# A change to a kernel

A Trainium2 kernel in raw Bass. Each change is traced through the code before it is run; then its result is given, and at the end why.

## The inputs

From the reference program:

~~~python
D_MODEL = 1024
BATCH = 1
SEQ = 256
DEPTH = 1
DEC_BATCH = 1
DEC_SEQ = 1024
PAST_LEN = 512
GRID_W = 64
HEAD_DIM = 64
ATTN_SCALE = HEAD_DIM ** -0.5
EPS = 1e-6
NA_HEADS = 8
NA_WIDTH = NA_HEADS * HEAD_DIM
NA_KH = 8
NA_KW = 16
NA_QCB = 16
NA_KCB = 32
NA_NCB = GRID_W // NA_QCB
WA_Q_HEADS = 8
WA_KV_HEADS = 2
WA_GROUP = WA_Q_HEADS // WA_KV_HEADS
WA_WIDTH = WA_Q_HEADS * HEAD_DIM
WA_KV_WIDTH = WA_KV_HEADS * HEAD_DIM
WINDOW = 128
WA_BLOCK = 128
ROPE_HALF = HEAD_DIM // 2
ROPE_BASE = 10000.0
IN_SPLITS = (NA_WIDTH, NA_WIDTH, NA_WIDTH, NA_WIDTH,
             WA_WIDTH, WA_KV_WIDTH, WA_KV_WIDTH, WA_WIDTH,
             D_MODEL, D_MODEL)
D_IN = 4 * NA_WIDTH + 2 * WA_WIDTH + 2 * WA_KV_WIDTH + 2 * D_MODEL
kernel_name = "hybrid_natten_swa_diffusion_step"
_drawn_inputs = setup_inputs
def setup_inputs(seed: int = 0) -> dict:
    key = jax.random.key(seed)
    ks = jax.random.split(key, 20)
    f32 = jnp.float32
    nrm = lambda k, shp, s: jax.random.normal(k, shp, f32) * s
    return {
        "x_prompt": nrm(ks[0], (BATCH, SEQ, D_MODEL), 1.0),
        "x_sample": nrm(ks[1], (DEC_BATCH, DEC_SEQ, D_MODEL), 1.0),
        "cache_a_k": nrm(ks[2], (DEC_BATCH, DEPTH, PAST_LEN, NA_HEADS, HEAD_DIM), 1.0),
        "cache_a_v": nrm(ks[3], (DEC_BATCH, DEPTH, PAST_LEN, NA_HEADS, HEAD_DIM), 1.0),
        "cache_b_k": nrm(ks[4], (DEC_BATCH, DEPTH, PAST_LEN, WA_KV_HEADS, HEAD_DIM), 1.0),
        "cache_b_v": nrm(ks[5], (DEC_BATCH, DEPTH, PAST_LEN, WA_KV_HEADS, HEAD_DIM), 1.0),
        "c": nrm(ks[6], (DEC_BATCH, D_MODEL), 1.0),
        "c_ctx": nrm(ks[7], (D_MODEL,), 1.0),
        "w_ada": nrm(ks[8], (DEPTH, D_MODEL, 3 * D_MODEL), D_MODEL ** -0.5),
        "b_ada": nrm(ks[9], (DEPTH, 3 * D_MODEL), 0.02),
        "w_in": nrm(ks[10], (DEPTH, D_MODEL, D_IN), D_MODEL ** -0.5),
        "rpb_a": nrm(ks[11], (DEPTH, NA_HEADS, 2 * NA_KH - 1, 2 * NA_KW - 1), 0.1),
        "sink_b": nrm(ks[12], (DEPTH, WA_Q_HEADS), 0.5),
        "w_br_a": nrm(ks[13], (DEPTH, NA_WIDTH, D_MODEL), NA_WIDTH ** -0.5),
        "w_br_b": nrm(ks[14], (DEPTH, WA_WIDTH, D_MODEL), WA_WIDTH ** -0.5),
        "w_out": nrm(ks[15], (DEPTH, D_MODEL, D_MODEL), D_MODEL ** -0.5),
        "final_norm_g": 1.0 + nrm(ks[16], (D_MODEL,), 0.02),
    }
def setup_inputs(seed=0):
    import zlib
    import numpy as np
    out = dict(_drawn_inputs(seed))
    spreads = {}
    factors = {'cache_a_k': 3.364,
     'cache_a_v': 3.015,
     'cache_b_k': 3.808,
     'cache_b_v': 3.406,
     'rpb_a': 64.0,
     'sink_b': 28.856,
     'final_norm_g': 8.197}
    for name, (base, spread) in spreads.items():
        noise = np.random.default_rng([zlib.crc32(name.encode()), seed]).standard_normal(out[name].shape)
        drawn = base * np.exp(spread * noise) if base else spread * noise
        out[name] = __import__('jax').numpy.asarray(drawn.astype(out[name].dtype))
    for name, factor in factors.items():
        out[name] = (out[name] * factor).astype(out[name].dtype)
    return out
~~~

## The kernel

This version passes the check below. Parts that the changes do not touch are left out, as marked.

~~~python
from contextlib import ExitStack
import numpy as np
import concourse.bass as bass
from concourse import mybir
F32 = mybir.dt.float32
F32R = mybir.dt.float32r
ALU = mybir.AluOpType
ACT = mybir.ActivationFunctionType
AX = mybir.AxisListType
P = 128
D = 1024
KD = D // P
LAT, PROMPT = 1024, 256
TOK = LAT + PROMPT
PAST = 512
HD = 64
GRID_W = 64
ROWS = LAT // GRID_W
NA_HEADS, NA_KH, NA_KW = 8, 8, 16
# ... lines 20 to 32 left out
VH = 10
GROUPS = [(0, 512), (512, 512), (1024, 256)]
GATE_BLOCKS = 24
GPP = 3
UNITS = [(0, 0, 512), (0, 512, 384), (0, 896, 384), (1, 0, 384), (1, 384, 384), (1, 768, 512),
         (2, 0, 384), (2, 384, 384), (2, 768, 256), (2, 1024, 256)]
NU = len(UNITS)
ENDS = [3, 6, 10]
# ... lines 41 to 45 left out
def split_mm(eng, out, lhs, rhs, n_k):
    for k in range(n_k):
        for i, (a, b) in enumerate(((0, 0), (0, 1), (1, 0))):
            mm = eng.matmul(out, lhs(a, k), rhs(b, k), start=(k == 0 and i == 0), stop=(k == n_k - 1 and i == 2))
    return mm
def front(nc, io, block, left, right, right_later, ident, scol, hm, wv, wkb, wt, wraw, craw, w_in, w_hi, w_lo):
    def sem(name):
        return nc.alloc_semaphore(name=name)
    ccol, bcol, modf, ss, rms, rstd, epsc = left["ccol"], left["bcol"], left["modf"], left["ss"], left["rms"], left["rstd"], left["epsc"]
    x1, x2, h32, pick = left["x1"], left["x2"], left["h32"], left["pick"]
    wada, x0 = right["wada"], right["x0"]
    cos, sin, raw, swp, rot = (right_later[n] for n in ("cos", "sin", "raw", "swp", "rot"))
    kst, vst, vout, kout, gw = (right_later[n] for n in ("kst", "vst", "vout", "kout", "gw"))
    mod_ps, t_ps, k_ps, v_ps = (right_later[n] for n in ("mod_ps", "t_ps", "k_ps", "v_ps"))
    junk = left["junk"]
    scl = left["scl"]
    modrow = h32[0:4, :, :]
# ... lines 63 to 84 stand in the diff
    sq_done, rms_done, rstd_done, xn_done, xt_done = (
        sem(n) for n in ("sq_done", "rms_done", "rstd_done", "xn_done", "xt_done"))
    h_done, hi_done, lo_done, wv_hi, wv_lo, wk_hi, wk_lo = (
        sem(n) for n in ("h_done", "hi_done", "lo_done", "wv_hi", "wv_lo", "wk_hi", "wk_lo"))
    k_mm, k_raw, k_swp, k_cos, k_sin, k_rot, k_hi, k_lo, k_copy = (
        sem(n) for n in ("k_mm", "k_raw", "k_swp", "k_cos", "k_sin", "k_rot", "k_hi", "k_lo", "k_copy"))
    mm_done, v_hi, v_lo, v_copy, out_done = (sem(n) for n in ("v_mm", "v_hi", "v_lo", "v_copy", "out_done"))
    v_out = [sem(f"v_out{i}") for i in range(4)]
# ... lines 93 to 99 stand in the diff
    def ring_wait(eng, n):
        eng.wait_ge(ring_in[n % RING], 16 * (n // RING + 1))
    def released(eng, n):
        half, k = n // KD, n % KD
        if (half, k) in SPLIT:
            eng.wait_ge(mod_lo, SPLIT.index((half, k)) + 1)
# ... lines 106 to 112 stand in the diff
    def values_split(n, part):
        k0, nk = VK[n % 3]
        return wv[:, part, k0:k0 + nk, (n // 3) * HW:(n // 3 + 1) * HW]
    def wgate(kg):
        return (gw, craw)[kg % 2]
    def tokens(g):
        return XG[g][0] * P, XG[g][1] * P
    @block.sync
    def _(sp):
        def load_x(g):
# ... lines 123 to 128 stand in the diff
                released(sp, n - RING)
            sp.dma_start(ring(n), io["w_ada"][k * P:(k + 1) * P, half * D:(half + 1) * D]).then_inc(ring_in[n % RING], 16)
        def load_keys():
            released(sp, KEYS - RING)
            sp.dma_start(ring(KEYS), io["w_kb"]).then_inc(ring_in[KEYS % RING], 16)
        def load_v(m):
            n = VALUES + m
            released(sp, n - RING)
            k0, nk = VK[m % 3]
            sp.dma_start(values_raw(m), io["w_v"][:, k0:k0 + nk, (m // 3) * HW:(m // 3 + 1) * HW]
                         ).then_inc(ring_in[n % RING], 16)
        def load_gate(kg):
            if kg >= 2:
                sp.wait_ge(g_acc, 2 * (kg - 1))
            sp.dma_start(wgate(kg)[:, :], io["w_ada"][kg * P:(kg + 1) * P, 2 * D:3 * D]).then_inc(wg_in[kg % 2], 16)
# ... lines 144 to 148 left out
        def store_v(u):
            t, n = UNITS_V[u]
            if t >= 8:
                e = t - 8
                sp.wait_ge(v_copy, 2 * e + n + 1)
                if n == 0:
                    sp.dma_start(io["new_av"][e * P:(e + 1) * P, 0:HW], vout[:, e, 0:HW]).then_inc(out_done, 16)
                else:
                    sp.dma_start(io["new_av"][e * P:(e + 1) * P, HW:], vout[:, e, HW:8 * HD]).then_inc(out_done, 16)
                    sp.dma_start(io["new_bv"][e * P:(e + 1) * P, :], vout[:, e, 8 * HD:]).then_inc(out_done, 16)
            sp.wait_ge(v_lo, u + 1)
            sp.dma_start(io["v_d"][t * P:(t + 1) * P, n * 2 * HW:(n + 1) * 2 * HW],
                         vst[:, u % 4, :, :].rearrange("p h c -> p (h c)").bitcast(F32)).then_inc(v_out[u % 4], 16)
        sp.dma_start(ccol[:, :, :], io["c_col"]).then_inc(small_in, 16)
        sp.dma_start(bcol[:, :], io["b_col"]).then_inc(small_in, 16)
        for k in range(4):
            load_ada(0, k)
# ... lines 166 to 189 stand in the diff
            load_gate(kg)
            store_v(GATE_AT + kg - 2)
        sp.wait_ge(lo_done, len(CHUNK))
        load_tile(0)
# ... lines 194 to 199 left out
        store_v(GATE_AT + 7)
        load_tile(2)
        for u in range(16, 2 * TT):
            store_v(u)
# ... lines 204 to 210 stand in the diff
                                     ).then_inc(out_done, 16)
        sp.wait_ge(g_row, 2)
        sp.dma_start(io["gate_d"], grow).then_inc(out_done, 16)
    @block.gpsimd
    def _(pool):
        pool.memset(scol[:, :, 2:4], 0.0).then_inc(const_set, 1)
        pool.memset(epsc[:, :], EPS).then_inc(const_set, 1)
        pool.memset(pick[:, :], 0.0).then_inc(const_set, 1)
        pool.wait_ge(const_set, 3)
        pool.memset(pick[:, 0:1], 1.0).then_inc(const_set, 1)
        pool.memset(pick[:, 3:4], 1.0).then_inc(const_set, 1)
    @block.tensor
# ... lines 223 to 243 stand in the diff
            if half == 1:
                pe.wait_ge(mod_ready, 2)
            for b in range(KD):
                if b % 4 == 0:
                    pe.wait_ge(mod_row, 2 * half + b // 4 + 1)
                blk = half * KD + b
                mm = pe.transpose(mod_ps[:, 4 * blk:4 * blk + 4], modrow[:, b // 4, (b % 4) * P:(b % 4 + 1) * P],
                                  ident[0:4, 0:4])
            mm.then_inc(mod_col, 1)
        def transposed(i):
            g, k = CHUNK[i]
            pe.wait_ge(xn_done, XG[g][0] + XG[g][1])
            if i >= 2:
                pe.wait_ge(h_done, i - 1)
            for t in range(XG[g][1]):
                mm = pe.transpose(t_ps[:, i % 2, t * P:(t + 1) * P], x(g)[:, t, k * P:(k + 1) * P], ident[:, :])
            mm.then_inc(xt_done, 1)
        def keys_chunk(g, k):
            t0, n = tokens(g)
            pe.wait_ge(lo_done, g * KD + k + 1)
            for i, (a, b) in enumerate(((0, 0), (0, 1), (1, 0))):
                mm = pe.matmul(k_ps[:, 0:n], wkb[:, a, k * P:(k + 1) * P], hm[:, b, k, t0:t0 + n],
                               start=(k == 0 and i == 0), stop=(k == KD - 1 and i == 2))
            if k == KD - 1:
# ... lines 268 to 285 stand in the diff
                     lambda b, k: wv[:, b, k, n * HW:(n + 1) * HW], KD).then_inc(mm_done, 1)
        def gate_sum():
            pe.wait_ge(g_acc, 2 * KD)
            pe.wait_ge(const_set, 5)
            pe.wait_ge(h_done, len(CHUNK))
            for c in range(2):
                for s in range(2):
                    mm = pe.matmul(t_ps[0:2, c, :], pick[:, 2 * s:2 * s + 2], gacc[:, s, c * 512:(c + 1) * 512],
                                   start=(s == 0), stop=(s == 1))
            mm.then_inc(g_mm, 1)
        pe.wait_ge(scl_done, 2)
        pe.wait_ge(const_set, 1)
        for half, k in MODS:
            if (half, k) == (1, 5):
                pe.wait_ge(ident_in, 16)
# ... lines 301 to 338 stand in the diff
        def square(g, t):
            n = XG[g][0] + t
            if t == 0:
                act.wait_ge(x_in[g], 16)
            if n > 0 and g > 0:
                act.wait_ge(sq_done, n)
            act.activation(x1[:, t, :] if g == 0 else junk[:, :], x(g)[:, t, :], ACT.Square, accum_out=ss[:, n:n + 1]).then_inc(sq_done, 1)
        def root(g):
            t0, n = XG[g]
            act.wait_ge(sq_done, t0 + n)
            act.activation(rms[:, t0:t0 + n], ss[:, t0:t0 + n], ACT.Sqrt, bias=epsc[:, 0:1], scale=1.0 / D
                           ).then_inc(rms_done, 1)
        def values_high(m):
            ring_wait(act, VALUES + m)
# ... lines 353 to 359 stand in the diff
            act.activation(h32[:, i % 2, 0:n], t_ps[:, i % 2, 0:n], ACT.Identity,
                           bias=modf[:, k, stream:stream + 1], scale=modf[:, KD + k, stream:stream + 1]
                           ).then_inc(h_done, 1)
        def keys(g):
# ... lines 364 to 375 stand in the diff
            if u >= 4:
                act.wait_ge(v_out[u % 4], (u // 4) * 16)
            if t >= 8:
                act.activation(vout[:, t - 8, n * HW:(n + 1) * HW], v_ps[:, u % 4, 0:HW], ACT.Copy).then_inc(v_copy, 1)
            act.activation(vst[:, u % 4, :, 0:HD], v_ps[:, u % 4, 0:HW].rearrange("p (h c) -> p h c", c=HD), ACT.Copy
                           ).then_inc(v_hi, 1)
            if u in TILE_AT:
                i = TILE_AT.index(u)
                act.wait_ge(w_in, 16 * (i + 1))
                if i == 2:
                    act.wait_ge(g_mm, 1)
                act.activation(wt[:, TILE_SLOT[i], 0, :], wraw[:, :], ACT.Copy, scale=KEY_SCALE if i == 2 else 1.0
                               ).then_inc(w_hi, 1)
# ... lines 389 to 441 stand in the diff
    def _(dve):
        def normalise(g):
            t0, n = XG[g]
            dve.wait_ge(rms_done, g + 1)
# ... lines 446 to 453 stand in the diff
            half, k = SPLIT[j]
# ... lines 455 to 460 stand in the diff
                              ).then_inc(wv_lo, 1)
        def parts(i):
            g, k = CHUNK[i]
            t0, n = tokens(g)
            dve.wait_ge(h_done, i + 1)
            dve.tensor_copy(hm[:, 0, k, t0:t0 + n], h32[:, i % 2, 0:n]).then_inc(hi_done, 1)
            dve.wait_ge(hi_done, i + 1)
            dve.tensor_tensor(hm[:, 1, k, t0:t0 + n], h32[:, i % 2, 0:n], hm[:, 0, k, t0:t0 + n].bitcast(F32),
                              ALU.subtract).then_inc(lo_done, 1)
# ... lines 470 to 484 stand in the diff
            dve.tensor_copy(kst[:, 0, t0:t0 + n], rot[:, 0:n]).then_inc(k_hi, 1)
            dve.wait_ge(k_hi, g + 1)
            dve.tensor_tensor(kst[:, 1, t0:t0 + n], rot[:, 0:n], kst[:, 0, t0:t0 + n].bitcast(F32), ALU.subtract
                              ).then_inc(k_lo, 1)
        def value(u):
            dve.wait_ge(v_hi, u + 1)
            dve.tensor_tensor(vst[:, u % 4, :, HD:], v_ps[:, u % 4, 0:HW].rearrange("p (h c) -> p h c", c=HD),
                              vst[:, u % 4, :, 0:HD].bitcast(F32), ALU.subtract).then_inc(v_lo, 1)
            if u in TILE_AT:
                i = TILE_AT.index(u)
                dve.wait_ge(w_hi, i + 1)
                dve.scalar_tensor_tensor(out=wt[:, TILE_SLOT[i], 1, :], in0=wraw[:, :],
                                         scalar=KEY_SCALE if i == 2 else 1.0,
                                         in1=wt[:, TILE_SLOT[i], 0, :].bitcast(F32), op0=ALU.mult, op1=ALU.subtract
                                         ).then_inc(w_lo, 1)
            if GATE_AT <= u < GATE_AT + KD:
                gate_product(u - GATE_AT)
        def gate_product(kg):
# ... lines 503 to 509 stand in the diff
                    dve.wait_ge(g_acc, 2 * (kg - 1) + s + 1)
                    dve.scalar_tensor_tensor(out=gacc[:, s, :], in0=wgate(kg)[:, :], scalar=scol[:, kg, s:s + 1],
                                             in1=gacc[:, s, :], op0=ALU.mult, op1=ALU.add).then_inc(g_acc, 1)
        mods = mod_ps[:, 0:8 * KD].rearrange("p (b s) -> p b s", s=4)
        bias = bcol[:, :].rearrange("p (b o) -> p b o", o=1)
        dve.wait_ge(silu_done, 1)
# ... lines 516 to 536 stand in the diff
                          ).then_inc(mod_ready, 1)
        dve.wait_ge(mod_ready, 1)
        dve.tensor_tensor(modf[:, 0:KD, :], modf[:, 0:KD, :], mods[:, 0:KD, 2:4], ALU.add).then_inc(mod_ready, 1)
# ... lines 540 to 576 stand in the diff
        dve.wait_ge(g_mm, 1)
        for c in range(2):
            dve.tensor_tensor(grow[:, c * 512:(c + 1) * 512], t_ps[0:2, c, :], brow[c], ALU.add).then_inc(g_row, 1)
        value(19)
    return [(v_out[i], 16 * 2 * TT // 4) for i in range(4)] + [(out_done, 192)], v_lo
SWAP16 = [(i + 16) % 32 for i in range(32)]
def pairs(nc, io, block, hm, ident, wt, wraw, craw, w_in, w_hi, w_lo, tiles, own, counts, earlier_stage, branch, f=None):
    A = branch == "a"
    def sem(name):
        return nc.alloc_semaphore(name=f"{name}_{branch}")
# ... lines 587 to 593 left out
    if A:
        comb = own["comb"]
        kout = otmp[:, 0:PROMPT]
    else:
        band, raw, swp, rot, cos, sin = (own[n] for n in ("band", "raw", "swp", "rot", "cos", "sin"))
# ... lines 599 to 609 left out
    NG = PROJ * 3
# ... lines 611 to 766 left out
        for done, count in stored:
# ... lines 768 to 773 left out
    def _(pe):
        def body(p, last):
            pb = p + base
            pe.wait_ge(exp_done, pb * 2 * STEPS)
            def project(n):
                i, g, bank = PROJECTED[n]
                t0, tn = GROUPS[g]
# ... lines 781 to 785 left out
                mm = split_mm(pe, s_ps[:, bank, 0:tn], lambda a, k: tile(i, a, k),
                              lambda b, k: hm[:, b, k, t0:t0 + tn], KD)
                mm.then_inc(proj_done, 1)
            def unit(u):
                b, t0, n = UNITS[u]
# ... lines 791 to 796 left out
                mm = split_mm(pe, d_ps[:, 0:n], lambda a, k: tile(i, a, k), lambda b, k: hm[:, b, k, t0:t0 + n], KD)
                mm.then_inc(d_done, 1)
            def score(s, t, out, rhs, head=None):
# ... lines 800 to 805 left out
                cols = lambda ap: ap[..., q0:q0 + P]
                pe.matmul(out, cols(q1[:, h, :]), rhs(h, slice(0, P)), start=True, stop=False)
                return pe.matmul(out, cols(q2[:, h, :]), rhs(h, slice(0, P)), start=False, stop=True)
            def scores(s):
# ... lines 810 to 824 left out
                for t in range(2):
                    if s == 0:
                        for head in range(2):
                            mm = score(s, t, prompt_scores(t, head), lambda h, r: kk[r, h, LAT:TOK], head)
# ... lines 829 to 831 left out
                    mm = score(s, t, near_bank(s, t), lambda h, r: kk[r, h, near])
                mm.then_inc(s_done, 1)
            def transposes(s, c):
# ... lines 835 to 839 left out
                for b, (kb, t) in enumerate(chunk_blocks(s)[c]):
                    mm = pe.transpose(t_ps[:, n % 2, b * P:(b + 1) * P], probs_block(s, t, kb), ident[:, :])
# ... lines 842 to 1070 left out
    def _(dve):
# ... lines 1072 to 1078 left out
        def body(p, last):
# ... lines 1080 to 1094 left out
            def projected(n):
# ... lines 1096 to 1123 left out
                elif A:
# ... lines 1125 to 1130 left out
                    for h in range(2):
                        r = slice(h * HD, (h + 1) * HD)
                        last = dve.tensor_tensor(by_column(kk[(1 - h) * HD:(2 - h) * HD, h, :], g), rows(bank[r, :], g),
                                                 by_column(kk[r, h, :], g).bitcast(F32), ALU.subtract)
                    last.then_inc(x_used, 1)
                else:
# ... lines 1137 to 1152 left out
                    for h in range(2):
                        r = slice(h * HD, (h + 1) * HD)
                        last = dve.tensor_tensor(q2[r, h, tok], rot[r, 0:tn], q1[r, h, tok].bitcast(F32), ALU.subtract)
# ... lines 1156 to 1203 left out
            def normalise(s):
                dve.wait_ge(exp_done, pb * 2 * STEPS + 2 * s + 2)
                if s > 0:
                    dve.wait_ge(p_done, pb * 2 * STEPS + 2 * s)
                n = 4 if s == 0 else 2
                if A:
                    dve.reciprocal(rden[:, 0:n], den[:, 0:n]).then_inc(r_done, 1)
                else:
                    dve.wait_ge(esk_done, p * 2 * STEPS + 2 * s + 2)
                    dve.tensor_tensor(den2[:, 0:n], den[:, 0:n], esk[:, 0:n], ALU.add).then_inc(den_done, 1)
                    dve.wait_ge(den_done, p * STEPS + s + 1)
                    dve.reciprocal(rden[:, 0:n], den2[:, 0:n]).then_inc(r_done, 1)
                dve.wait_ge(r_done, pb * STEPS + s + 1)
                for t in range(2):
                    if s == 0:
                        for h in range(2):
                            c = 2 * t + h
                            scaled = dve.tensor_scalar(prompt_probs(t, h), prompt_probs(t, h), rden[:, c:c + 1], None,
                                                       ALU.mult)
                        scaled.then_inc(p_done, 1)
                        continue
                    dve.tensor_scalar(probs_run(s, t), probs_run(s, t), rden[:, t:t + 1], None, ALU.mult
                                      ).then_inc(p_done, 1)
# ... lines 1227 to 1240 left out
            def add_halves(s):
# ... lines 1242 to 1246 left out
                if s == 0:
                    for h in range(2):
                        c = slice(2 * h * P, 2 * (h + 1) * P)
                        last = dve.tensor_tensor(ost[HD * h:HD * h + HD, LAT:TOK], o_ps[0:HD, c], otmp[0:HD, c], ALU.add)
# ... lines 1251 to 1257 left out
                else:
                    for t in range(2):
                        last = dve.tensor_tensor(ost[HD * t:HD * t + HD, (s - 1) * P:s * P],
# ... lines 1261 to 1300 left out
CT = 256
# ... lines 1302 to 1320 left out
    for which, d in enumerate(("gates_d", "o_d")):
# ... lines 1322 to 1336 left out
    def sem(name):
        return nc.alloc_semaphore(name=f"{name}_f")
# ... lines 1339 to 1344 left out
def finish(nc, io, block, f, counts, w_lo, o_out_a, ko_out, o_out, x_used):
    def sem(name):
        return nc.alloc_semaphore(name=f"{name}_f")
    og, oz, oz0, gt, tp, mg, x, y, gate, gain = (
        f[n] for n in ("og", "oz", "oz0", "gt", "tp", "mg", "x", "y", "gate", "gain"))
    ss, rms, rstd, epsc = (f[n] for n in ("ss", "rms", "rstd", "epsc"))
# ... lines 1351 to 1353 left out
    s_done, m_done, exp_done, c_split, lo_done, o_done, g_done, pvb_done = (
# ... lines 1355 to 1360 left out
    x_in, y_out = [sem("x_in0"), sem("x_in1")], [sem("y_out0"), sem("y_out1")]
    gate_in, gain_in, eps_set = sem("gate_in"), sem("gain_in"), sem("eps_set")
    y_mm, gated, res, sq_done, rms_done, r_done, y_done = (
        sem(n) for n in ("y_mm", "gated", "res", "sq", "rms", "r", "y"))
# ... lines 1365 to 1373 left out
    def _(sp):
# ... lines 1375 to 1411 left out
        def body(i, first, last):
# ... lines 1413 to 1430 left out
            stream = io["gate_d"][bass.ds(i // (LAT // CT), 1), :].to_broadcast([P, D])
# ... lines 1432 to 1448 left out
    def _(act):
# ... lines 1450 to 1456 left out
        def root(i, e):
            act.wait_ge(res, i * 4 + 2 * e + 2)
            act.activation(x[:, e, :], y[:, e, :], ACT.Square, accum_out=ss[:, e:e + 1]).then_inc(sq_done, 1)
            act.wait_ge(sq_done, i * 2 + e + 1)
            act.activation(rms[:, e:e + 1], ss[:, e:e + 1], ACT.Sqrt, bias=epsc[:, 0:1], scale=1.0 / D
                           ).then_inc(rms_done, 1)
# ... lines 1463 to 1504 left out
    def _(pe):
        pe.wait_ge(exp_done, ALL * 2 * STEPS)
        def body(i, first, last):
# ... lines 1508 to 1532 left out
            def output(e, n, k):
                for q, (a, b) in enumerate(((0, 0), (0, 1), (1, 0))):
                    mm = pe.matmul(y_ps[:, e, n * 512:(n + 1) * 512], mg[:, a, k, e * P:(e + 1) * P],
# ... lines 1536 to 1555 left out
    def _(dve):
# ... lines 1557 to 1571 left out
        def body(i, first, last):
# ... lines 1573 to 1592 left out
            for e in range(2):
# ... lines 1594 to 1596 left out
                for n in range(2):
                    half = slice(n * 512, (n + 1) * 512)
                    dve.wait_ge(y_mm, i * 4 + 2 * e + n + 1)
                    dve.tensor_tensor(y[:, e, half], y_ps[:, e, half], gate[:, half], ALU.mult).then_inc(gated, 1)
                    dve.wait_ge(gated, i * 4 + 2 * e + n + 1)
                    dve.tensor_tensor(y[:, e, half], y[:, e, half], x[:, e, half], ALU.add).then_inc(res, 1)
# ... lines 1603 to 1609 left out
def build(nc, io):
    w_in, w_hi, w_lo = (nc.alloc_semaphore(name=n) for n in ("w_in", "w_hi", "w_lo"))
# ... lines 1612 to 1615 left out
    with ExitStack() as ctx:
        hm = sb(ctx, "h", [P, 2, KD, TOK], F32R)
        ident = sb(ctx, "ident_sb", [P, P])
        with ExitStack() as first:
            small = {n: sb(first, n, shape, side="right") for n, shape in (
                ("ccol", [P, KD, 2]), ("scol", [P, KD, 4]), ("bcol", [P, 2 * KD]), ("modf", [P, 2 * KD, 2]),
                ("ss", [P, 12]), ("rms", [P, 12]), ("rstd", [P, 12]), ("epsc", [P, 1]), ("pick", [P, 4]))}
            small["scl"] = sb(first, "scl", [P, KD, 4], F32R, "right")
            small["junk"] = sb(first, "junk", [P, D], mybir.dt.bfloat16, "right")
            wv = sb(first, "wv", [P, 2, KD, VH * HD], F32R, "right")
            wkb = sb(first, "wkb", [P, 2, D], F32R, "right")
            with ExitStack() as begin:
                left = dict(small, x1=sb(begin, "x1", [P, 4, D]), x2=sb(begin, "x2", [P, 2, D]),
                            h32=sb(begin, "h32", [P, 2, 512]))
                right = dict(wada=sb(begin, "wada", [P, 6, D], side="right"), x0=sb(begin, "x0", [P, 4, D], side="right"))
            wt = sb(ctx, "wt", [P, 3, 2, D], F32R)
            wraw = sb(ctx, "wraw", [P, D])
# ... lines 1633 to 1640 stand in the diff
        tiles = {n: sb(ctx, n, shape, dt) for n, shape, dt in (
            ("q1", [P, 2, TOK], F32R), ("q2", [P, 2, TOK], F32R), ("kk", [P, 2, TOK], F32R), ("kc", [P, 2, PAST], F32R),
            ("ost", [P, TOK], F32), ("otmp", [P, 4 * P], F32), ("mn", [P, 4], F32),
# ... lines 1644 to 1655 left out
        with ExitStack() as region:
            own_b = {n: sb(region, n + "_b", shape, dt) for n, shape, dt in (
                ("vw", [P, 8, 2 * HD], F32R), ("vc", [P, PAST // P, 1, 2 * HD], F32R), ("vp", [P, 2, 2 * HD], F32R),
                ("band", [P, NB], F32), ("gap0", [P, GAP0], F32), ("raw", [P, 512], F32), ("swp", [P, 512], F32),
                ("rot", [P, 512], F32), ("gap1", [P, GAP1], F32), ("cos", [P, LAT], F32), ("sin", [P, LAT], F32))}
# ... lines 1661 to 1679 left out
        own_f.update(wb=wb, wo=wo, stage=[x[:, 0, :], x[:, 1, :], wraw[:, :], craw[:, :]])
# ... lines 1681 to 1691 left out
def constants():
# ... lines 1693 to 1695 left out
    half = HD // 2
# ... lines 1697 to 1700 left out
    cos, sin = np.cos(ang).astype(np.float32), np.sin(ang).astype(np.float32)
    c["cos"] = np.tile(np.concatenate([cos, cos], 1).reshape(HD, LAT), (2, 1))
    c["sin"] = np.tile(np.concatenate([-sin, sin], 1).reshape(HD, LAT), (2, 1))
    return c
def neighbourhood():
    r, q = np.arange(P)[:, None] // CW, np.arange(P)[:, None] % CW
    kr, kc = np.arange(P)[None] // CW, np.arange(P)[None] % CW
    first = np.clip(r - NA_KH // 2, 0, ROWS - NA_KH)
# ... lines 1709 to 1717 left out
def layout(x_prompt, x_sample, cache_a_k, cache_a_v, cache_b_k, cache_b_v, c, c_ctx, w_ada, b_ada, w_in, rpb_a,
# ... lines 1719 to 1730 left out
    cols = f(w_in)[0].reshape(KD, P, -1).transpose(1, 0, 2)
# ... lines 1732 to 1755 left out
    io = {}
# ... lines 1757 to 1759 left out
        io[name] = nc.dram_tensor(name, shape, F32, kind="Internal").ap()
    for name, shape in OUTS.items():
        io[name] = nc.dram_tensor(name, shape, F32, kind="ExternalOutput").ap()
# ... lines 1763 to 1769 left out
~~~

## The check

Each version is built for the chip and then run in the instruction-level simulator with its race detector on. The run must end, and the outputs must be finite and agree with the reference within bounds. A version can fail by a data race, a semaphore race, a deadlock, NaN or inf, wrong values, a read of memory that it has not written, or a refusal by the build. The simulator fills memory that was never written with NaN and refuses most reads of bytes that still belong to an earlier tile.

## Change 1, to the kernel above

~~~diff
--- before.py
+++ after.py
@@ -63,22 +63,26 @@
     gacc = x1[:, 2:4, :]
     grow = sin[0:2, :]
     brow = [raw[0:2, :], swp[0:2, :]]
-    XG = [(0, 4), (4, 4), (8, 2)]
-    CHUNK = [(g, k) for g in range(3) for k in range(KD)]
+    XG = [(0, 2), (2, 2), (4, 4), (8, 2)]
+    NX = len(XG)
+    PROMPT_G = NX - 1
+    CHUNK = [(g, k) for g in range(NX) for k in range(KD)]
     TT = TOK // P
     HW = VH * HD // 2
     VK = [(0, 3), (3, 3), (6, 2)]
-    UNITS_V = [(t, 0) for t in range(4)] + [(t, 1) for t in range(4)] + [(t, n) for t in range(4, TT) for n in range(2)]
+    UNITS_V = [(0, 0), (1, 0), (0, 1), (1, 1)] + [(t, n) for t in range(2, TT) for n in range(2)]
     TILE_AT = [14, 16, 19]
     TILE_SLOT = [2, 0, 1]
     GATE_AT = 8
     RING = 8
     SHIFT, SCALE, KEYS, VALUES = 0, 8, 16, 17
-    MODS = [(0, k) for k in (0, 2, 1, 4, 3, 6, 5, 7)] + [(1, k) for k in (0, 2, 1, 4, 3, 5, 7, 6)]
-    SPLIT = [(0, k) for k in (1, 3, 5, 7)] + [(1, k) for k in (1, 3, 5, 6)]
-    ENDS = [7, 6]
+    MODS = [(0, k) for k in (0, 1, 2, 4, 3, 5, 6, 7)] + [(1, k) for k in (0, 1, 3, 2, 4, 5, 6, 7)]
+    SPLIT = [(0, k) for k in (1, 2, 3, 5, 6, 7)] + [(1, k) for k in (0, 1, 2, 4, 5, 6)]
+    FIRSTS, ENDS = [0, 0], [7, 7]
+    SLOTS = KD
     small_in, ident_in, const_set, table_in = (sem(n) for n in ("small_in", "ident_in", "const_set", "table_in"))
-    x_in = [sem(f"x_in{g}") for g in range(3)]
+    x_in = [sem(f"x_in{g}") for g in range(NX)]
+    x_in0b = sem("x_in0b")
     ring_in = [sem(f"ring_in{i}") for i in range(RING)]
     silu_done, scl_done, mod_hi, mod_lo, ada_used, mod_mm, mod_row, mod_col, mod_ready = (
         sem(n) for n in ("silu_done", "scl_done", "mod_hi", "mod_lo", "ada_used", "mod_mm", "mod_row", "mod_col", "mod_ready"))
@@ -93,7 +97,7 @@
     wg_in = [sem(f"wg_in{i}") for i in range(2)]
     g_acc, g_mm, g_row = (sem(n) for n in ("g_acc", "g_mm", "g_row"))
     def x(g):
-        return (x0, x1, x2)[g]
+        return (x0[:, 0:2, :], x0[:, 2:4, :], x1, x2)[g]
     def ring(n):
         s = n % RING
         return wada[:, s, :] if s < 6 else x2[:, s - 6, :]
@@ -106,7 +110,7 @@
         else:
             eng.wait_ge(ada_used, MODS.index((half, k)) - half + 1)
     def mod_part(j, part):
-        return hm[:, part, j, 0:D]
+        return hm[:, part, j % SLOTS, 0:D]
     def values_raw(n):
         k0, nk = VK[n % 3]
         return ring(VALUES + n)[:, 0:nk * HW].rearrange("p (k c) -> p k c", c=HW)
@@ -123,6 +127,9 @@
             t0, n = XG[g]
             sp.dma_start(x(g)[:, :, :], io["x"][t0 * P:(t0 + n) * P, :].rearrange("(t p) d -> p t d", p=P)
                          ).then_inc(x_in[g], 16)
+        def load_first_x():
+            for t, done in ((0, x_in[0]), (1, x_in0b)):
+                sp.dma_start(x0[:, t, :], io["x"][t * P:(t + 1) * P, :]).then_inc(done, 16)
         def load_ada(half, k):
             n = (SHIFT, SCALE)[half] + k
             if n >= RING:
@@ -166,24 +173,29 @@
         sp.dma_start(ident[:, :], io["ident"]).then_inc(ident_in, 16)
         for k in range(4, KD):
             load_ada(0, k)
-        load_x(0)
-        for k in range(KD):
+        for k in range(KD - 1):
             load_ada(1, k)
+        load_first_x()
+        load_ada(1, KD - 1)
         load_keys()
-        for m in range(6):
+        for m in range(3):
+            load_v(m)
+        load_x(1)
+        for m in range(3, 6):
             load_v(m)
         sp.wait_ge(sq_done, XG[0][1])
-        load_x(1)
+        load_x(2)
+        sp.wait_ge(wk_lo, 2)
         sp.wait_ge(wv_lo, 6)
-        load_x(2)
         sp.dma_start(cos[:, :], io["cos"]).then_inc(table_in, 16)
         sp.dma_start(sin[:, :], io["sin"]).then_inc(table_in, 16)
-        sp.wait_ge(xn_done, XG[1][0])
+        load_x(3)
+        sp.wait_ge(xn_done, XG[2][0])
         load_gate(0)
         load_gate(1)
         for u in range(GATE_AT):
             store_v(u)
-        sp.wait_ge(k_rot, 2)
+        sp.wait_ge(k_rot, PROMPT_G)
         for c in range(2):
             sp.dma_start(brow[c], io["b_gate"][:, c * 512:(c + 1) * 512].to_broadcast([2, 512])).then_inc(table_in, 16)
         for kg in range(2, 6):
@@ -204,7 +216,7 @@
             if u == 17:
                 sp.wait_ge(k_copy, 1)
                 sp.dma_start(io["new_bk"], kout[:, :]).then_inc(out_done, 16)
-                sp.wait_ge(k_lo, 3)
+                sp.wait_ge(k_lo, NX)
                 for part in range(2):
                     for kv in range(2):
                         sp.dma_start(io["kb_d"][kv, part], kst[kv * HD:(kv + 1) * HD, part, :].bitcast(F32)
@@ -223,21 +235,23 @@
     def _(pe):
         def modulation(half, k):
             n = (SHIFT, SCALE)[half] + k
-            end = k == ENDS[half]
+            end, first = k == ENDS[half], k == FIRSTS[half]
             if (half, k) in SPLIT:
                 j = SPLIT.index((half, k))
                 pe.wait_ge(mod_lo, j + 1)
                 for c in range(2):
                     for part in range(2):
                         mm = pe.matmul(v_ps[0:4, 2 * half + c, :], scl[:, k, :], mod_part(j, part)[:, c * 512:(c + 1) * 512],
-                                       start=False, stop=(end and part == 1))
+                                       start=(first and part == 0), stop=(end and part == 1))
                     if end:
                         mm.then_inc(mod_mm, 1)
             else:
                 ring_wait(pe, n)
                 for c in range(2):
                     mm = pe.matmul(v_ps[0:4, 2 * half + c, :], scol[:, k, :], ring(n)[:, c * 512:(c + 1) * 512],
-                                   start=(k == 0), stop=False)
+                                   start=first, stop=end)
+                    if end:
+                        mm.then_inc(mod_mm, 1)
             if not end:
                 mm.then_inc(ada_used, 1)
         def columns(half):
@@ -268,18 +282,16 @@
                 mm.then_inc(k_mm, 1)
         def value_unit(u):
             t, n = UNITS_V[u]
-            pe.wait_ge(lo_done, KD * (1 if t < 4 else 2 if t < 8 else 3))
-            if u == 0:
+            pe.wait_ge(lo_done, KD * ([t0 <= t < t0 + tn for t0, tn in XG].index(True) + 1))
+            if t == 0:
                 for m, (k0, nk) in enumerate(VK):
-                    pe.wait_ge(wv_lo, m + 1)
+                    pe.wait_ge(wv_lo, 3 * n + m + 1)
                     for k in range(k0, k0 + nk):
                         for i, (a, b) in enumerate(((0, 0), (0, 1), (1, 0))):
-                            mm = pe.matmul(v_ps[:, 0, 0:HW], hm[:, a, k, 0:P], wv[:, b, k, 0:HW],
+                            mm = pe.matmul(v_ps[:, u, 0:HW], hm[:, a, k, 0:P], wv[:, b, k, n * HW:(n + 1) * HW],
                                            start=(k == 0 and i == 0), stop=(k == KD - 1 and i == 2))
                 mm.then_inc(mm_done, 1)
                 return
-            if u == 4:
-                pe.wait_ge(wv_lo, 6)
             if u >= 4:
                 pe.wait_ge(v_lo, u - 3)
             split_mm(pe, v_ps[:, u % 4, 0:HW], lambda a, k: hm[:, a, k, t * P:(t + 1) * P],
@@ -301,38 +313,50 @@
                 columns(0)
             modulation(half, k)
         transposed(0)
+        transposed(1)
         columns(1)
-        transposed(1)
-        pe.wait_ge(wk_lo, 1)
         for k in range(KD):
             if k + 2 < KD:
                 transposed(k + 2)
+            if k % 4 == 0:
+                pe.wait_ge(wk_lo, k // 4 + 1)
             keys_chunk(0, k)
-        for u in range(3):
-            value_unit(u)
-        for j in range(4):
+        value_unit(0)
+        value_unit(1)
+        for j in range(2):
             transposed(KD + 2 * j)
             transposed(KD + 2 * j + 1)
-            value_unit(3 + j)
-        value_unit(7)
+            value_unit(2 + j)
         pe.wait_ge(k_raw, 1)
         for k in range(KD):
+            if k + 4 < KD:
+                transposed(KD + k + 4)
             keys_chunk(1, k)
-        for j in range(4):
-            value_unit(8 + j)
+        value_unit(4)
+        for j in range(3):
             transposed(2 * KD + 2 * j)
             transposed(2 * KD + 2 * j + 1)
-        for u in range(12, 16):
-            value_unit(u)
+            value_unit(5 + j)
+        transposed(2 * KD + 6)
+        transposed(2 * KD + 7)
         pe.wait_ge(k_raw, 2)
         for k in range(KD):
             keys_chunk(2, k)
+        for j in range(4):
+            value_unit(8 + j)
+            transposed(3 * KD + 2 * j)
+            transposed(3 * KD + 2 * j + 1)
+        for u in range(12, 16):
+            value_unit(u)
+        pe.wait_ge(k_raw, 3)
+        for k in range(KD):
+            keys_chunk(3, k)
         value_unit(16)
         value_unit(17)
         value_unit(18)
         gate_sum()
         value_unit(19)
-        pe.wait_ge(k_raw, 3)
+        pe.wait_ge(k_raw, NX)
         pe.wait_ge(g_row, 2)
     @block.scalar
     def _(act):
@@ -353,7 +377,7 @@
             act.activation(values_split(m, 0), values_raw(m), ACT.Copy).then_inc(wv_hi, 1)
         def modulate(i):
             g, k = CHUNK[i]
-            n, stream = XG[g][1] * P, int(g == 2)
+            n, stream = XG[g][1] * P, int(g == PROMPT_G)
             act.wait_ge(xt_done, i + 1)
             if i >= 2:
                 act.wait_ge(lo_done, i - 1)
@@ -364,12 +388,12 @@
             n = tokens(g)[1]
             act.wait_ge(k_mm, g + 1)
             if g == 0:
-                act.wait_ge(wv_lo, 6)
-            if g == 1:
-                act.wait_ge(k_swp, 1)
-            if g == 2:
-                act.wait_ge(k_lo, 2)
-            act.activation((rot if g == 2 else raw)[:, 0:n], k_ps[:, 0:n], ACT.Copy).then_inc(k_raw, 1)
+                act.wait_ge(wv_lo, 3)
+            elif g < PROMPT_G:
+                act.wait_ge(k_swp, g)
+            else:
+                act.wait_ge(k_lo, g)
+            act.activation((rot if g == PROMPT_G else raw)[:, 0:n], k_ps[:, 0:n], ACT.Copy).then_inc(k_raw, 1)
         def value(u):
             t, n = UNITS_V[u]
             act.wait_ge(mm_done, u + 1)
@@ -389,53 +413,67 @@
         def mod_high(j):
             half, k = SPLIT[j]
             ring_wait(act, (SHIFT, SCALE)[half] + k)
+            if j >= SLOTS:
+                act.wait_ge(ada_used, MODS.index(SPLIT[j - SLOTS]) + 1)
             act.activation(mod_part(j, 0), ring((SHIFT, SCALE)[half] + k), ACT.Copy).then_inc(mod_hi, 1)
         act.wait_ge(small_in, 32)
         act.activation(scol[:, :, 0:2], ccol[:, :, :], ACT.Silu).then_inc(silu_done, 1)
-        for j in range(4):
+        act.wait_ge(const_set, 2)
+        act.activation(rms[:, TT:TT + 1], epsc[:, 0:1], ACT.Sqrt)
+        for j in range(len(SPLIT)):
             mod_high(j)
-        for t in range(2):
-            square(0, t)
-        mod_high(4)
-        act.wait_ge(const_set, 2)
+        square(0, 0)
         root(0)
-        for j in range(5, 8):
-            mod_high(j)
-        ring_wait(act, KEYS)
-        act.activation(wkb[:, 0, :], ring(KEYS), ACT.Copy).then_inc(wk_hi, 1)
-        values_high(0)
         act.wait_ge(mod_mm, 3)
         act.wait_ge(mod_col, 1)
         act.activation(modrow[:, 0, :], v_ps[0:4, 2, :], ACT.Copy).then_inc(mod_row, 1)
-        values_high(1)
-        values_high(2)
+        ring_wait(act, KEYS)
+        act.activation(wkb[:, 0, :], ring(KEYS), ACT.Copy).then_inc(wk_hi, 1)
         act.wait_ge(mod_ready, 4)
         for i in range(KD):
             modulate(i)
+        for m in range(3):
+            values_high(m)
         for t in range(XG[1][1]):
             square(1, t)
         root(1)
+        keys(0)
         for m in range(3, 6):
             values_high(m)
-        keys(0)
-        for u in range(3):
-            value(u)
-        for j in range(4):
-            modulate(KD + 2 * j)
-            modulate(KD + 2 * j + 1)
-            value(3 + j)
-        for t in range(XG[2][1]):
-            square(2, t)
+        value(0)
+        square(2, 0)
+        value(1)
+        modulate(KD)
+        modulate(KD + 1)
+        square(2, 1)
+        value(2)
+        modulate(KD + 2)
+        modulate(KD + 3)
+        square(2, 2)
+        for k in range(4, KD):
+            modulate(KD + k)
+        value(3)
+        square(2, 3)
         root(2)
-        value(7)
         keys(1)
+        value(4)
+        for j in range(3):
+            modulate(2 * KD + 2 * j)
+            modulate(2 * KD + 2 * j + 1)
+            value(5 + j)
+        modulate(2 * KD + 6)
+        modulate(2 * KD + 7)
+        for t in range(XG[3][1]):
+            square(3, t)
+        root(3)
+        keys(2)
         for j in range(4):
             value(8 + j)
-            modulate(2 * KD + 2 * j)
-            modulate(2 * KD + 2 * j + 1)
+            modulate(3 * KD + 2 * j)
+            modulate(3 * KD + 2 * j + 1)
         for u in range(12, 16):
             value(u)
-        keys(2)
+        keys(3)
         for u in range(16, 2 * TT):
             value(u)
     @block.vector
@@ -446,8 +484,6 @@
             dve.reciprocal(rstd[:, t0:t0 + n], rms[:, t0:t0 + n]).then_inc(rstd_done, 1)
             dve.wait_ge(rstd_done, g + 1)
             for t in range(n):
-                if g == 0 and t == 2:
-                    mod_low(5)
                 dve.tensor_scalar(x(g)[:, t, :], x(g)[:, t, :], rstd[:, t0 + t:t0 + t + 1], None, ALU.mult
                                   ).then_inc(xn_done, 1)
         def mod_low(j):
@@ -455,6 +491,11 @@
             dve.wait_ge(mod_hi, j + 1)
             dve.tensor_tensor(mod_part(j, 1), ring((SHIFT, SCALE)[half] + k), mod_part(j, 0).bitcast(F32), ALU.subtract
                               ).then_inc(mod_lo, 1)
+        def keys_low(piece):
+            cols = slice(piece * 512, (piece + 1) * 512)
+            dve.wait_ge(wk_hi, 1)
+            dve.tensor_tensor(wkb[:, 1, cols], ring(KEYS)[:, cols], wkb[:, 0, cols].bitcast(F32), ALU.subtract
+                              ).then_inc(wk_lo, 1)
         def values_low(m):
             dve.wait_ge(wv_hi, m + 1)
             dve.tensor_tensor(values_split(m, 1), values_raw(m), values_split(m, 0).bitcast(F32), ALU.subtract
@@ -470,15 +511,15 @@
         def keys(g):
             t0, n = tokens(g)
             dve.wait_ge(k_raw, g + 1)
-            if g < 2:
+            if g < PROMPT_G:
                 dve.wait_ge(table_in, 32)
-                dve.tensor_tensor(rot[:, :], raw[:, :], cos[:, t0:t0 + n], ALU.mult).then_inc(k_cos, 1)
-                dve.stream_shuffle(swp[:, :], raw[:, :], SWAP16).then_inc(k_swp, 1)
+                dve.tensor_tensor(rot[:, 0:n], raw[:, 0:n], cos[:, t0:t0 + n], ALU.mult).then_inc(k_cos, 1)
+                dve.stream_shuffle(swp[:, 0:n], raw[:, 0:n], SWAP16).then_inc(k_swp, 1)
                 dve.wait_ge(k_swp, g + 1)
-                dve.tensor_tensor(swp[:, :], swp[:, :], sin[:, t0:t0 + n], ALU.mult).then_inc(k_sin, 1)
+                dve.tensor_tensor(swp[:, 0:n], swp[:, 0:n], sin[:, t0:t0 + n], ALU.mult).then_inc(k_sin, 1)
                 dve.wait_ge(k_sin, g + 1)
                 dve.wait_ge(k_cos, g + 1)
-                dve.tensor_tensor(rot[:, :], rot[:, :], swp[:, :], ALU.add).then_inc(k_rot, 1)
+                dve.tensor_tensor(rot[:, 0:n], rot[:, 0:n], swp[:, 0:n], ALU.add).then_inc(k_rot, 1)
                 dve.wait_ge(k_rot, g + 1)
             else:
                 dve.tensor_copy(kout[:, :], rot[:, 0:n]).then_inc(k_copy, 1)
@@ -503,7 +544,7 @@
             dve.wait_ge(wg_in[kg % 2], 16 * (kg // 2 + 1))
             for s in range(2):
                 if kg == 0:
-                    dve.wait_ge(xt_done, 2 * KD)
+                    dve.wait_ge(xt_done, PROMPT_G * KD)
                     dve.tensor_scalar(gacc[:, s, :], wgate(kg)[:, :], scol[:, kg, s:s + 1], None, ALU.mult
                                       ).then_inc(g_acc, 1)
                 else:
@@ -516,21 +557,17 @@
         dve.tensor_copy(scl[:, :, 0:2], scol[:, :, 0:2]).then_inc(scl_done, 1)
         dve.wait_ge(scl_done, 1)
         dve.tensor_tensor(scl[:, :, 2:4], scol[:, :, 0:2], scl[:, :, 0:2].bitcast(F32), ALU.subtract).then_inc(scl_done, 1)
-        for j in range(4):
+        for j in range(7):
             mod_low(j)
         dve.wait_ge(mod_mm, 2)
         for c in range(2):
             dve.tensor_copy(modrow[:, c, :], v_ps[0:4, c, :]).then_inc(mod_row, 1)
-        dve.wait_ge(x_in[0], 16)
-        for t in range(2, XG[0][1]):
-            dve.tensor_tensor_reduce(x1[:, t, :], x0[:, t, :], x0[:, t, :], 1.0, 0.0, ALU.mult, ALU.add, ss[:, t:t + 1]
-                                     ).then_inc(sq_done, 1)
-        mod_low(4)
+        for j in range(7, len(SPLIT)):
+            mod_low(j)
+        dve.wait_ge(x_in0b, 16)
+        dve.tensor_tensor_reduce(x1[:, 1, :], x0[:, 1, :], x0[:, 1, :], 1.0, 0.0, ALU.mult, ALU.add, ss[:, 1:2]
+                                 ).then_inc(sq_done, 1)
         normalise(0)
-        mod_low(6)
-        mod_low(7)
-        dve.wait_ge(wk_hi, 1)
-        dve.tensor_tensor(wkb[:, 1, :], ring(KEYS), wkb[:, 0, :].bitcast(F32), ALU.subtract).then_inc(wk_lo, 1)
         dve.wait_ge(small_in, 32)
         dve.wait_ge(mod_col, 1)
         dve.tensor_tensor(modf[:, 0:KD, :], mods[:, 0:KD, 0:2], bias[:, 0:KD, :].to_broadcast([P, KD, 2]), ALU.add
@@ -540,37 +577,51 @@
         dve.wait_ge(mod_mm, 4)
         dve.wait_ge(mod_row, 3)
         dve.tensor_copy(modrow[:, 1, :], v_ps[0:4, 3, :]).then_inc(mod_row, 1)
-        values_low(0)
         dve.wait_ge(mod_col, 2)
         dve.scalar_tensor_tensor(out=modf[:, KD:, :], in0=mods[:, KD:, 0:2], scalar=1.0,
                                  in1=bias[:, KD:, :].to_broadcast([P, KD, 2]), op0=ALU.add, op1=ALU.add
                                  ).then_inc(mod_ready, 1)
         dve.wait_ge(mod_ready, 3)
         dve.tensor_tensor(modf[:, KD:, :], modf[:, KD:, :], mods[:, KD:, 2:4], ALU.add).then_inc(mod_ready, 1)
-        for i in range(KD):
+        keys_low(0)
+        parts(0)
+        parts(1)
+        keys_low(1)
+        for i in range(2, KD):
             parts(i)
-        values_low(1)
-        values_low(2)
+        for m in range(3):
+            values_low(m)
         normalise(1)
         for m in range(3, 6):
             values_low(m)
-        for u in range(3):
-            value(u)
-        for j in range(4):
-            parts(KD + 2 * j)
-            parts(KD + 2 * j + 1)
-            value(3 + j)
+        value(0)
+        value(1)
+        parts(KD)
+        parts(KD + 1)
+        value(2)
+        for k in range(2, KD):
+            parts(KD + k)
+        value(3)
         keys(0)
         normalise(2)
-        value(7)
+        value(4)
+        for j in range(3):
+            parts(2 * KD + 2 * j)
+            parts(2 * KD + 2 * j + 1)
+            value(5 + j)
+        parts(2 * KD + 6)
+        parts(2 * KD + 7)
         keys(1)
+        normalise(3)
         for j in range(4):
             value(8 + j)
-            parts(2 * KD + 2 * j)
-            parts(2 * KD + 2 * j + 1)
+            parts(3 * KD + 2 * j)
+            parts(3 * KD + 2 * j + 1)
+            if j == 0:
+                keys(2)
         for u in range(12, 16):
             value(u)
-        keys(2)
+        keys(3)
         for u in range(16, 19):
             value(u)
         dve.wait_ge(table_in, 64)
@@ -1633,8 +1684,8 @@
             craw = sb(ctx, "craw", [P, D])
             later = {n: sb(first, n, shape, dt, "right") for n, shape, dt in (
                 ("cos", [P, LAT], F32), ("sin", [P, LAT], F32), ("raw", [P, 512], F32), ("swp", [P, 512], F32),
-                ("rot", [P, 512], F32), ("kst", [P, 2, TOK], F32R), ("vst", [P, 4, VH // 2, 2 * HD], F32R),
-                ("vout", [P, 2, VH * HD], F32), ("kout", [P, PROMPT], F32), ("gw", [P, D], F32))}
+                ("rot", [P, 512], F32), ("kst", [P, 2, TOK], F32R), ("vout", [P, 2, VH * HD], F32),
+                ("kout", [P, PROMPT], F32), ("vst", [P, 4, VH // 2, 2 * HD], F32R), ("gw", [P, D], F32))}
             for n, shape in (("mod_ps", [P, 512]), ("t_ps", [P, 2, 512]), ("k_ps", [P, 512])):
                 later[n] = ps(first, n, shape)
             later["v_ps"] = ps(first, "v_ps", [P, 4, 512])
~~~

### Trace

1. Hunks in order.
 - XG becomes four groups (0,2),(2,2),(4,4),(8,2). CHUNK is 32 long; UNITS_V, MODS, SPLIT (12), FIRSTS/ENDS, `SLOTS` and `x_in0b` change.
 - x(g) slices x0; mod_part uses `j % SLOTS`.
 - SP: split first load, reordered ring and x loads, new waits `wk_lo` 2, `k_rot` 3, `k_lo` 4.
 - PE: start/stop flags, value_unit waits, new chunk order.
 - ACT: PROMPT_G, keys waits, slot wait in mod_high, dummy Sqrt, new order.
 - DVE: keys_low in two pieces, sliced keys, gate wait on `xt_done` 24, new order.
 - build: vst moves after vout and kout.

2. Modulation accumulation, v_ps banks 0..3. Half 0 starts at (0,0), unsplit: `start=first` per c. It ends at (0,7), split: stop on part 1, with `mod_mm` raised per c. Half 1 starts at (1,0), split: `first and part == 0`, once per c, c being the outer loop. It ends at (1,7), unsplit, and the new `if end` raises `mod_mm` per c. Total 4, as waited for. Each bank gets one start, on its first matmul, as the Trainium skill's PSUM page asks of an accumulation group.

3. Is a mod_part slot rewritten while PE reads it? j=8..11 reuse slots 0..3, owned by (0,1),(0,2),(0,3),(0,5) at MODS indices 1,2,4,5. The waits are `ada_used` 2,3,5,6, and no end falls before those, so counts match. mod_low(j) follows `mod_hi`, so part 1 is covered too. Slot 5, holding (0,7), which raises no ada_used, is not reused.

4. Ring release. n=16 needs (1,0): mod_lo 7. n=17,18 need mod_lo 8, 9. n=19 needs (1,3): index 10, value 10; the increments up to there are 7 + 3 = 10. n=20..22 need mod_lo 10, 11, 12. Could (1,7) be asked for, value 15 against only 14 increments? That needs n=23, and the last is 22. Slot 7 (x2[1]) is overwritten by load_x(3), after `wv_lo` 6; values_low follows DVE's `wait_ge(mod_mm, 4)`, so PE's read of ring(15) is over.

5. Startup cycle? DVE does mod_low 0..6, waits mod_mm 2, copies modrow, then does 7..11. PE (1,1) needs mod_lo 8, behind mod_mm 2, which (0,7) already gave. columns(0) at (1,5) needs mod_row 2, available. ACT's square(0,0) follows all mod_high; DVE's tensor_tensor_reduce waits `x_in0b`; SP issues load_first_x after load_ada(1,6), whose release needs no x data. root(0) waits for both squares: sq_done 2 can be met only by both. No cycle.

6. h32 as modrow: ACT writes row 0 after mod_col 1, DVE row 1 after mod_row 3; modulate(0) waits mod_ready 4, after mod_col 2. PE's columns(1) waits mod_row 4, so all v_ps banks are evacuated before value_unit(0). hm is overwritten by parts(0) only after mod_mm 4. All closed.

7. wkb halves: wk_lo 1 covers columns 0:512, chunks 0..3; `k % 4 == 0` waits 1 then 2 before chunk 4. keys_low(1) follows parts(1), which needs PE's first two transposes and columns(1), all ahead of the first wk_lo wait. Slot 0 is not reused until SP has wk_lo 2.

8. Tables over the ring. cos to kst is 4+4+2+2+2+10 = 24 KiB, exactly wada. If right-side space grows downward, raw and swp lie in slot 3, values m=2. ACT's keys(0) waits `wv_lo` 3, so m=0..2 are consumed; an upward layout would put raw in slot 2, m=1, covered too. cos and sin follow wv_lo 6 and wk_lo 2; DVE writes of rot, swp and kst follow table_in 32.

9. vst over x0. vout 5 + kout 1 + vst 10 = 16 KiB, still x0. With downward growth, vst has the low 10 KiB: slots 0..2 end at 7.5 KiB inside x0[0:2], and slot 3 runs 7.5 to 10 KiB into x0[2]. Values 0..2 are written while group 1 still needs x0[2:4]; group 0 was transposed before (modulate(7) waited xt_done 8). value(3) comes after modulate(15), hence xt_done 16. vout and kout are written much later. The allocator's direction is not printed; `side="right"` with the left tensors growing to meet it is the reading used. Under the opposite reading slot 0 would touch x0[1] and x0[2], so this is the place of least certainty.

10. x1 and x2. load_x(2) waits sq_done 2, so both squares that used x1 as scratch are done. gacc (x1[2:4]) is written after `xt_done` 24, all of group 2. wt slot 2 over x2 is first written at u=14, behind modulate(31). rms column 10 of 12 is the dummy's target; nothing else uses it, and epsc is the second memset on GpSimd's FIFO, under const_set 2.

11. PE, ACT and DVE order, middle part. PE value 0, 1; transposes 8, 9; value 2 (wv_lo 6); transpose 10 needs h_done 9, modulate(8), which ACT reaches after value(1) and square(2,0). x_in[2] needs only sq_done 2 and earlier loads. keys_chunk(1,k) needs lo_done 9+k, while transposes 12..15 run four ahead, each needing h_done 11..14; modulate and parts follow. ACT's keys(1) waits k_swp 1 from DVE keys(0), after value(3). DVE normalise(2) needs root(2), ahead of keys(1) on ACT. No cycle.

12. Later part. Transposes 16..23 pair with values 5..7. PE waits k_raw 2, already ACT's keys(1). ACT keys(2) waits k_swp 2; DVE keys(1) precedes normalise(3), whose root(3) precedes ACT keys(2). value(8) does gate 0; DVE keys(2) follows parts(25), raising k_rot 3, which lets SP load gate 2 before gate_product(2) in value(10). load_gate(5) needs g_acc 8, from value(11). lo_done 32 follows, then load_tile(0). Some SP lines here are left out; gates 6 and 7 rest on them, and the diff leaves them alone.

13. Keys data: tokens 0:256, 256:512, 512:1024 are rotated with `0:n` slices; group 3 uses rot after k_lo 3. raw's next writer waits k_swp g, behind k_cos on DVE's FIFO. PE waits k_raw 1, 2, 3 before restarting k_ps. brow enters raw and swp after k_rot 3.

14. Value units: u=0 is (0,0), u=2 is (0,1), both with t==0 and bank u, waiting wv_lo 1..3 and 4..6. u=1 and 3 take the generic path after those waits. From u=4, u = 2t+n, so stores to new_av and `2*e+n+1` hold. lo_done thresholds are 8, 16, 24, 32 by group, reached before each unit.

15. Nothing found fails. The riskiest new access is vst slot 3 over x0[2], closed by value(3) standing after `modulate(KD + k)` for k to 7. Forecast: the version passes; the remaining doubt lies in the allocation direction and in left-out lines.

Verdict before the run: it passes the check (chance of passing: 85 in 100).

### Result

The version passed the check. It also gave the right result on a Trainium2 chip.

## Why change 1 passed

A near version failed with a data race:

~~~text
RaceCondition: Single-core race (core 0)
WRITE(raw) without proper synchronization with prior op READ(wada) which is DVE instruction #47, but this WRITE is only synchronized with DVE instructions through #46.
Prior Instruction I-1445 : DVE TensorTensor wait:S[wv_hi]>=3 out=[dt.float32r@wv_set+8960:[[10240, 128], [640, 2], [1, 320]]] in=[dt.float32@wada_set+3072:[[6144, 128], [1, 640]], dt.float32@wv_set+3840:[[10240, 128], [640, 2], [1, 320]]] op=AluOpType.subtract  update:S[wv_lo]++1
[cut]
~~~

From that version to this one:

~~~diff
--- before.py
+++ after.py
@@ -389,5 +389,5 @@
             act.wait_ge(k_mm, g + 1)
             if g == 0:
-                act.wait_ge(wv_lo, 2)
+                act.wait_ge(wv_lo, 3)
             elif g < PROMPT_G:
                 act.wait_ge(k_swp, g)
@@ -1685,6 +1685,6 @@
             later = {n: sb(first, n, shape, dt, "right") for n, shape, dt in (
                 ("cos", [P, LAT], F32), ("sin", [P, LAT], F32), ("raw", [P, 512], F32), ("swp", [P, 512], F32),
-                ("rot", [P, 512], F32), ("kst", [P, 2, TOK], F32R), ("vst", [P, 4, VH // 2, 2 * HD], F32R),
-                ("vout", [P, 2, VH * HD], F32), ("kout", [P, PROMPT], F32), ("gw", [P, D], F32))}
+                ("rot", [P, 512], F32), ("kst", [P, 2, TOK], F32R), ("vout", [P, 2, VH * HD], F32),
+                ("kout", [P, PROMPT], F32), ("vst", [P, 4, VH // 2, 2 * HD], F32R), ("gw", [P, D], F32))}
             for n, shape in (("mod_ps", [P, 512]), ("t_ps", [P, 2, 512]), ("k_ps", [P, 512])):
                 later[n] = ps(first, n, shape)
~~~

The tightest place is the reuse of `wada` by `raw`. `load_v(2)` is ring entry 19, and 19 % 8 = 3, so its raw values occupy slot 3, elements 3072 to 3711. `values_low(2)` reads them on the Vector engine. With the later tensors packed from the top, `cos` and `sin` take slots 5 and 4, `raw` takes 3584 to 4095 and `swp` 3072 to 3583. The first 128 elements of `raw` therefore share bytes with those values.

ACT's `keys(0)` writes `raw`. The new `act.wait_ge(wv_lo, 3)` makes it wait for all three first-half subtractions.

The near version waited for 2. Its message names a write of `raw` against a read at `wada_set+3072` by the subtract that raises `wv_lo`, and says the write is ordered only through DVE #46, one instruction short. Its output `wv_set+8960` is 5120 + 6·640: part 1, k from 6, which is `values_low(2)`.

The unchanged kernel waited for 6 there. The deciding rule, that a reused byte's last reader must be waited for, comes from the message; the count comes from the code.

Separately, `vst` lies over `x0`; slots 0 to 2 end at 7.5 KiB, inside `x0[0:2]`, and slot 3 is written only after group 1 is transposed.

The trace in hindsight. Step 12's pairing is loose, since only transposes 16..21 alternate with values 5..7 and transposes 22 and 23 follow value 7. Step 8 decided it: "ACT's keys(0) waits `wv_lo` 3, so m=0..2 are consumed". That is the very pair the near run caught with one count less. Step 9 assumed that right-side space grows downward, a guess about unprinted allocator code; step 8 checked `raw` under both directions. The message supports it, since `raw` meets slot 3 only that way; an upward layout would put it in slot 2. Step 9's doubt about `vst` over `x0` is thereby likely settled for the layout, and the pass shows no fault there. Step 12 rested gates 6 and 7 on left-out SP lines; the pass settles those for the simulator, and the chip result was right too. Step 15 ranked `vst` slot 3 riskiest; the run shows that the `raw` wait was as tight.

To carry over. When a wait count is lowered on a tensor that reuses freed staging space, map its bytes to the staging slots and check that the count includes the last reader of every slot it touches, even one it overlaps by only 128 elements.
